# A change to a kernel

A Trainium2 kernel in Tile. Each change is traced through the code before it is run; then its result is given, and at the end why.

## The inputs

From the reference program:

~~~python
D_MODEL = 2048
BATCH = 1
SEQ = 512
DEPTH = 1
ATTN_WIDTH = D_MODEL // 2
HEAD_DIM_ATTN = 128
N_HEADS_ATTN = ATTN_WIDTH // HEAD_DIM_ATTN
DILATION_PATTERNS = ((128, 1), (512, 4), (2048, 16))
RET_WIDTH = D_MODEL // 2
N_HEADS_RET = 4
RET_V_DIM = RET_WIDTH // N_HEADS_RET
RET_QK_DIM = RET_V_DIM // 2
RET_CHUNK = 128
MIX_WIDTH = ATTN_WIDTH + RET_WIDTH
IN_SPLIT_SIZES = (ATTN_WIDTH, ATTN_WIDTH, ATTN_WIDTH, ATTN_WIDTH,
                  N_HEADS_RET * RET_QK_DIM, N_HEADS_RET * RET_QK_DIM, RET_WIDTH, RET_WIDTH)
IN_PROJ_WIDTH = sum(IN_SPLIT_SIZES)
IN_SPLIT_IDX = tuple(int(i) for i in np.cumsum(IN_SPLIT_SIZES)[:-1])
NORM_EPS = 1e-6
MASK_VALUE = -1e30
kernel_name = "hybrid_dilated_attn_retention_encoder"
_drawn_inputs = setup_inputs
def setup_inputs(seed: int = 0) -> dict:
    key = jax.random.key(seed)
    ks = jax.random.split(key, 10)
    f32 = jnp.float32
    x = jax.random.normal(ks[0], (BATCH, SEQ, D_MODEL), f32)
    c = jax.random.normal(ks[1], (BATCH, D_MODEL), f32)
    norm_gain = 1.0 + 0.02 * jax.random.normal(ks[2], (DEPTH, D_MODEL), f32)
    w_ada = 0.5 * D_MODEL ** -0.5 * jax.random.normal(ks[3], (DEPTH, D_MODEL, 3 * D_MODEL), f32)
    b_ada = 0.02 * jax.random.normal(ks[4], (DEPTH, 3 * D_MODEL), f32)
    w_in = D_MODEL ** -0.5 * jax.random.normal(ks[5], (DEPTH, D_MODEL, IN_PROJ_WIDTH), f32)
    w_out = MIX_WIDTH ** -0.5 * jax.random.normal(ks[6], (DEPTH, MIX_WIDTH, D_MODEL), f32)
    gamma = 1.0 - jnp.exp2(-5.0 - jnp.arange(N_HEADS_RET, dtype=f32))
    base_logit = jnp.log(gamma) - jnp.log1p(-gamma)
    ret_decay_logit_f = base_logit[None] + 0.1 * jax.random.normal(ks[7], (DEPTH, N_HEADS_RET), f32)
    ret_decay_logit_b = base_logit[None] + 0.1 * jax.random.normal(ks[8], (DEPTH, N_HEADS_RET), f32)
    final_gain = 1.0 + 0.02 * jax.random.normal(ks[9], (D_MODEL,), f32)
    return {"x": x, "c": c, "norm_gain": norm_gain, "w_ada": w_ada, "b_ada": b_ada,
            "w_in": w_in, "w_out": w_out, "ret_decay_logit_f": ret_decay_logit_f,
            "ret_decay_logit_b": ret_decay_logit_b, "final_gain": final_gain}
def setup_inputs(seed=0):
    import zlib
    import numpy as np
    out = dict(_drawn_inputs(seed))
    spreads = {}
    factors = {'norm_gain': 8.0, 'b_ada': 3.662, 'final_gain': 2.789}
    for name, (base, spread) in spreads.items():
        noise = np.random.default_rng([zlib.crc32(name.encode()), seed]).standard_normal(out[name].shape)
        drawn = base * np.exp(spread * noise) if base else spread * noise
        out[name] = __import__('jax').numpy.asarray(drawn.astype(out[name].dtype))
    for name, factor in factors.items():
        out[name] = (out[name] * factor).astype(out[name].dtype)
    return out
~~~

## The kernel

This version passes the check below. Parts that the changes do not touch are left out, as marked.

~~~python
import math
from contextlib import ExitStack
import concourse.bass as bass
import concourse.tile as tile
from concourse import mybir
from concourse.masks import make_identity
from concourse._compat import with_exitstack
F32 = mybir.dt.float32
F32R = mybir.dt.float32r
I32 = mybir.dt.int32
AF = mybir.ActivationFunctionType
ALU = mybir.AluOpType
AX = mybir.AxisListType
PSUM = bass.MemoryType.PSUM
P = 128
D = 2048
S = 512
NT = S // P
NK = D // P
HD = 128
N_HEADS_A = 8
N_HEADS_R = 4
RET_V = 256
EPS = 1e-6
SLOPES = [2.0 ** (-8.0 * (h + 1.0) / N_HEADS_A) for h in range(N_HEADS_A)]
SCALE = HD ** -0.5
MASK = -1e30
TW = 2 * S - P
OFF = S - P
OFF_QA, OFF_KA, OFF_VA, OFF_ZA = 0, 1024, 2048, 3072
OFF_QR, OFF_KR, OFF_VR, OFF_ZR = 4096, 4608, 5120, 6144
UC = 256
CHUNKS = [1, 2, 2, 3, 4, 4]
N_PERSIST = 2
COPIES = ["av", "av", "aa", "aa"]
ADA_AT = [(), (), (0,), (1, 2, 3)]
N_DVE = 3
ADA_SPAN = 0.5
TAB_SPAN = 16
WARM = 9
WARM2 = 1
SUM_MM = (1,)
LATE_AT = 7, 8
EV_FIRST = True
RT_AT = [0, 1, 1]
DG_AT = [2, 2, 1]
SP_AT = [3, 3, 2]
PE_SCALED = [(), (), (2, 3), ()]
LAG = 3
RAW, WB, LOOK, LEAD, EB, YB = 3, 3, 2, 4, 1, 22
GR = 2
GATE_RATE = 0.9
N_FIRST = 13
AR = 3
@with_exitstack
def trunk_kernel(ctx, tc, x, c, norm_gain, w_ada, b_ada, w_in, w_out, dec_f, dec_b, final_gain, out):
    nc = tc.nc
    x2, o2 = x[0], out[0]
    wi, wo, wa = w_in[0], w_out[0], w_ada[0]
    const = ctx.enter_context(tc.tile_pool(name="const", bufs=1))
    wp = ctx.enter_context(tc.tile_pool(name="wp", bufs=2))
    psP = ctx.enter_context(tc.tile_pool(name="psP", bufs=4, space=PSUM))
    psA = ctx.enter_context(tc.tile_pool(name="psA", bufs=3, space=PSUM))
    psM = ctx.enter_context(tc.tile_pool(name="psM", bufs=1, space=PSUM))
    small = ctx.enter_context(tc.tile_pool(name="small", bufs=8))
    def bank(pool, nm):
        return pool.tile([P, 512], F32, tag="b", name=nm)
    turn = [0]
    def bank4(nm):
        turn[0] += 1
        return bank(psA if turn[0] % 4 else psM, nm)
    def f32(ap):
        return ap.bitcast(F32)
    def raw_tile():
        return wp.tile([P, 1024], F32, tag="raw", name="raw", bufs=RAW)
    def rsqrt_mean(dst, ss, inv_n, n):
        ms = small.tile([P, 4], F32, tag="ms", name="ms")
        nc.vector.tensor_scalar(ms[:, :n], ss, inv_n, EPS, op0=ALU.mult, op1=ALU.add)
        nc.gpsimd.tensor_tensor(dst, ms[:, :n], mhalf[:, :n], op=ALU.pow)
    def mm3(o, lh, ll, rh, rl, start, stop, swap=False):
        nc.tensor.matmul(o, lh, rh, start=start, stop=False, skip_group_check=True)
        for a, b in ((ll, rh), (lh, rl)) if swap else ((lh, rl), (ll, rh)):
            nc.tensor.matmul(o, a, b, start=False, stop=stop and b is (rl if swap else rh), skip_group_check=True)
    c_row = const.tile([NK, P], F32, name="c_row")
    hp_scope = ExitStack()
    hp = hp_scope.enter_context(tc.tile_pool(name="hp", bufs=1, side="right"))
    hh = [hp.tile([P, S], F32R, name=f"hh{k}") for k in range(NK)]
    groups = [range(sum(CHUNKS[:i]), sum(CHUNKS[: i + 1])) for i in range(len(CHUNKS))]
    xt_tiles = [hp.tile([P, len(g), S], F32, tag=f"g{i}", name=f"xT{i}") for i, g in enumerate(groups) if i]
    xt_tiles.insert(0, None)
    xT = {k: xt_tiles[i][:, k - g[0], :] for i, g in enumerate(groups) if i for k in g}
    hl = [None] * NK
    xn_scope = ExitStack()
    aap = xn_scope.enter_context(tc.tile_pool(name="aap", bufs=2, side="right"))
    x_scope = ExitStack()
    xp = x_scope.enter_context(tc.tile_pool(name="xp", bufs=1, side="right"))
    raw0 = []
    bg_row = const.tile([48, P], F32, name="bg_row")
    for n in range(4):
        raw = aap.tile([P, 1024], F32, tag="araw" if n < AR else "aacc", name="araw", bufs=AR if n < AR else None)
        rv = raw.rearrange("p (a b f) -> p a b f", a=4, b=2)
        for b in range(2):
            nc.sync.dma_start(
                rv[:, :, b],
                wa[n * 4 * P : (n + 1) * 4 * P, b * D : b * D + P].rearrange("(a p) f -> p a f", p=P),
            )
            if n + b == 0:
                nc.sync.dma_start(c_row, c.rearrange("b (k p) -> (b k) p", p=P))
        raw0.append(rv)
        if n == 1:
            nc.sync.dma_start(bg_row[0:32, :], b_ada[:, 0 : 2 * D].rearrange("b (k p) -> (b k) p", p=P))
            nc.sync.dma_start(bg_row[32:48, :], norm_gain.rearrange("b (k p) -> (b k) p", p=P))
    ssx = const.tile([P, NT, 2], F32, name="ssx")
    rsx = const.tile([P, NT], F32, name="rsx")
    xn = []
    for t in range(NT):
        xt = xp.tile([P, D], F32, name=f"xt{t}")
        for h in range(2):
            hs = slice(h * 1024, (h + 1) * 1024)
            nc.sync.dma_start(xt[:, hs], x2[t * P : (t + 1) * P, hs])
        xn.append(xt)
    ident = const.tile([P, P], F32, name="ident")
    make_identity(nc, ident)
    ones = const.tile([P, P], F32, name="ones")
    nc.gpsimd.memset(ones, 1.0)
    mhalf = const.tile([P, 4], F32, name="mhalf")
    nc.gpsimd.memset(mhalf, -0.5)
    mln2 = const.tile([P, 1], F32, name="mln2")
# ... lines 129 to 131 left out
    ct = const.tile([P, NK], F32, name="ct")
    ce = const.tile([P, NK], F32, name="ce")
# ... lines 134 to 137 left out
    av = const.tile([P, NK], F32, name="av")
    sv = const.tile([P, NK], F32, name="sv")
    md = const.tile([P, 2 * NK], F32, name="md")
    pin = tc.keep_in_program_order
    marks = {}
    def after(ins, ref):
        tc.add_manual_dep(
            ins.ins,
            ref.ins.name,
            mybir.DependencyInfo(mybir.DependencyClass.NoSync, mybir.DependencyReason.DATA),
            reason="after",
        )
    def make_h(k, nk, k_first):
        tmp = aap.tile([P, S], F32, tag="ht", name="ht", bufs=4)
        a, b = av[:, k : k + 1], sv[:, k : k + 1]
        nc.scalar.activation(hh[k], xT[k], AF.Identity, scale=a, bias=b)
        if k_first == 1:
            nc.vector.tensor_scalar(tmp, xT[k], a, b, op0=ALU.mult, op1=ALU.add)
        else:
            nc.scalar.activation(tmp, xT[k], AF.Identity, scale=a, bias=b)
        tmps[k] = tmp
    def make_hl(k, nk, k_first):
        if k == k_first:
            i = [g[0] for g in groups].index(k)
            new = hp.tile([P, nk, S], F32R, tag=f"g{i}", name=f"hl{k}")
            for j in range(nk):
                hl[k + j] = new[:, j, :]
        nc.vector.tensor_tensor(hl[k], tmps[k], f32(hh[k]), op=ALU.subtract)
    tmps = {}
    def h_pieces(k0, nk):
        return [(lambda f=f, k=k: f(k, nk, k0)) for f in (make_h, make_hl) for k in range(k0, k0 + nk)]
    def ada_pieces(k0, nk):
        n = nk * P
        acc = aap.tile([P, 2, 4 * P], F32, tag="aacc", name="aacc")
        npc = max(1, 1024 // (2 * n))
        raws = {}
        def load(kr):
            raw = aap.tile([P, 1024], F32, tag="araw", name="araw", bufs=AR)
            rv = raw[:, : npc * 2 * n].rearrange("p (a b f) -> p a b f", a=npc, b=2)
            src = wa[kr * P : (kr + npc) * P, 0 : 2 * D].rearrange(
                "(a p) (b f) -> p a b f", p=P, b=2
            )[:, :, :, k0 * P : k0 * P + n]
            if npc == 1:
                nc.sync.dma_start(rv[:, 0], src[:, 0])
            else:
                for b in range(2):
                    nc.sync.dma_start(rv[:, :, b], src[:, :, b])
            raws[kr] = rv
        def add(kr):
            rv = raws[kr]
            for a in range(npc):
                if kr + a == 0:
                    first = nc.scalar.activation(acc[:, :, :n], rv[:, a], AF.Copy, scale=ct[:, 0:1])
                    if k0 == 1:
                        after(first, marks["hh"])
                else:
                    ins = nc.vector.scalar_tensor_tensor(
                        acc[:, :, :n], rv[:, a], ct[:, kr + a : kr + a + 1], acc[:, :, :n],
                        op0=ALU.mult, op1=ALU.add,
                    )
                    if k0 == 1 and kr + a == 1:
                        after(ins, marks["hl"])
        def sums():
            ks = slice(k0, k0 + nk)
            sl = slice(NK + k0, NK + k0 + nk)
            if k0 in SUM_MM:
                ps = bank(psM, "psm")
                for b in range(2):
                    for j in range(nk):
                        nc.tensor.matmul(
                            ps[:, b * nk + j : b * nk + j + 1], acc[:, b, j * P : (j + 1) * P], ones[:, 0:1],
                            start=b + j == 0, stop=b + j == nk, skip_group_check=True,
                        )
                nc.vector.tensor_tensor(sv[:, ks], ps[:, 0:nk], bg[:, ks], op=ALU.add)
                nc.vector.tensor_tensor(av[:, ks], ps[:, nk : 2 * nk], bg[:, sl], op=ALU.add)
                nc.vector.tensor_tensor(av[:, ks], av[:, ks], bg[:, 32 + k0 : 32 + k0 + nk], op=ALU.mult)
                return
            for b in range(2):
                if b == 0 or nk > 2:
                    ps = bank(psM, "psm")
                    o = 0
                for j in range(nk):
                    cs = slice(o + j * P, o + (j + 1) * P)
                    nc.tensor.transpose(ps[:, cs], acc[:, b, j * P : (j + 1) * P], ident)
                for j in range(nk):
                    junk = aap.tile([P, P], F32, tag="junk", name="junk")
                    col = b * NK + k0 + j
                    cs = slice(o + j * P, o + (j + 1) * P)
                    nc.scalar.activation(junk, ps[:, cs], AF.Identity, accum_out=md[:, col : col + 1])
                o += nk * P
            nc.vector.tensor_tensor(sv[:, ks], md[:, ks], bg[:, ks], op=ALU.add)
            sl = slice(NK + k0, NK + k0 + nk)
            nc.vector.tensor_tensor(av[:, ks], md[:, sl], bg[:, sl], op=ALU.add)
            nc.vector.tensor_tensor(av[:, ks], av[:, ks], bg[:, 32 + k0 : 32 + k0 + nk], op=ALU.mult)
        krs = list(range(0, NK, npc))
        def step(i):
            if i >= AR:
                add(krs[i - AR])
            if i < len(krs):
                load(krs[i])
        return (
            [(lambda i=i: step(i)) for i in range(len(krs) + AR)]
            + [sums]
            + h_pieces(k0, nk)
        )
    nc.tensor.transpose(ps0[:, 64:112], bg_row, ident[0:48, 0:48])
    bg = const.tile([P, 48], F32, name="bg")
    nc.vector.tensor_copy(bg, ps0[:, 64:112])
    nc.vector.tensor_scalar_add(bg[:, 16:32], bg[:, 16:32], 1.0)
    acc0 = [aap.tile([P, 2 * P], F32, tag="acc0", name="acc0") for _ in range(2)]
# ... lines 248 to 253 left out
    rsb = aap.tile([P, S], F32, name="rsb", bufs=1)
    def sums0():
        psa = bank(psA, "psa")
        for i in range(2):
            for b in range(2):
                nc.tensor.matmul(
                    psa[:, b : b + 1], acc0[i][:, b * P : (b + 1) * P], ones[:, 0:1],
                    start=i + b == 0, stop=i == 1, skip_group_check=True,
                )
        return psa
    def shift_scale0(psa):
        nc.vector.tensor_tensor(sv[:, 0:1], psa[:, 0:1], bg[:, 0:1], op=ALU.add)
        nc.vector.tensor_tensor(av[:, 0:1], psa[:, 1:2], bg[:, NK : NK + 1], op=ALU.add)
        nc.vector.tensor_tensor(av[:, 0:1], av[:, 0:1], bg[:, 32:33], op=ALU.mult)
    def squares(t, h):
        sq = xp.tile([P, 1024], F32, tag="sq", name="sq")
        v = xn[t][:, h * 1024 : (h + 1) * 1024]
        marks["sq"] = pin(nc.scalar.activation(sq, v, AF.Square, accum_out=ssx[:, t, h : h + 1]))
    mss = {}
    def half_root(t):
        ms = mss[t] = small.tile([P, 2], F32, tag="ms2", name="ms2", bufs=2)
        pin(nc.vector.tensor_scalar(ms[:, 0:1], ssx[:, t, 0:1], 1.0 / D, EPS, op0=ALU.mult, op1=ALU.add))
    def roots(t):
        if t not in mss:
            half_root(t)
        ms = mss[t]
        pin(
            nc.vector.scalar_tensor_tensor(
                ms[:, 1:2], ssx[:, t, 1:2], 1.0 / D, ms[:, 0:1], op0=ALU.mult, op1=ALU.add
            )
        )
        nc.gpsimd.tensor_tensor(rsx[:, t : t + 1], ms[:, 1:2], mhalf[:, 0:1], op=ALU.pow)
    def spread(t):
        spread1(t)
        spread2(t)
    dgs = {}
    psbs = {}
    def spread1(t):
        dg = dgs[t] = xp.tile([P, P], F32, tag="dg", name="dg", bufs=2)
        marks["dg"] = pin(nc.vector.tensor_scalar_mul(dg, ident, rsx[:, t : t + 1]))
    def spread2(t):
        psb = bank(psA, "psb")[:, 0:P]
        pin(nc.tensor.matmul(psb, ones, dgs[t], start=True, stop=True))
        psbs[t] = psb
    def spread3(t):
        pin(nc.vector.tensor_copy(rsb[:, t * P : (t + 1) * P], psbs[t]))
    psx = {}
    def turned(t, b):
        ps = psx[t, b] = bank(psP, "psx")
        for j in range(b == 0, 4):
            k = 4 * b + j
            pin(nc.tensor.transpose(ps[:, j * P : (j + 1) * P], xn[t][:, k * P : (k + 1) * P], ident))
    def turned_scaled(t, b):
        ps = psx[t, b] = bank(psP, "psx")
        for j in range(4):
            k = 4 * b + j
            pin(
                nc.tensor.matmul(
                    ps[:, j * P : (j + 1) * P], xn[t][:, k * P : (k + 1) * P], dgs[t], start=True, stop=True
                )
            )
    def pieces(b):
        for i, g in enumerate(groups):
            lo, hi = max(g[0], 4 * b), min(g[-1] + 1, 4 * b + 4)
            if 0 < lo < hi:
                yield i, g, lo, hi
    def evacuated(t, b):
        for i, g, lo, hi in pieces(b):
            dst = xt_tiles[i][:, lo - g[0] : hi - g[0], t * P : (t + 1) * P]
            src = psx[t, b][:, (lo - 4 * b) * P : (hi - 4 * b) * P].rearrange("p (k f) -> p k f", k=hi - lo)
            pin(nc.scalar.copy(dst, src))
    def scaled(t, b):
        rt = rsb[:, t * P : (t + 1) * P].rearrange("p (a f) -> p a f", a=1)
        for i, g, lo, hi in pieces(b):
            dst = xt_tiles[i][:, lo - g[0] : hi - g[0], t * P : (t + 1) * P]
            src = psx[t, b][:, (lo - 4 * b) * P : (hi - 4 * b) * P].rearrange("p (k f) -> p k f", k=hi - lo)
            pin(nc.vector.tensor_tensor(dst, src, rt.to_broadcast([P, hi - lo, P]), op=ALU.mult))
    def k0_part(t):
        o = psk3[:, 0:P] if t == 3 else psk[:, t * P : (t + 1) * P]
        pin(nc.tensor.matmul(o, xn[t][:, 0:P], dgs[t], start=True, stop=True))
    hl[0] = hp.tile([P, 1, S], F32R, tag="g0", name="hl0")[:, 0, :]
    tmp0 = aap.tile([P, S], F32, tag="ht", name="ht", bufs=4)
    def h0_sum(cols, src):
        a, b = av[:, 0:1], sv[:, 0:1]
        marks["hh"] = pin(nc.scalar.activation(hh[0][:, cols], src, AF.Identity, scale=a, bias=b))
        pin(nc.vector.tensor_scalar(tmp0[:, cols], src, a, b, op0=ALU.mult, op1=ALU.add))
    def h0_low(cols):
        marks["hl"] = pin(nc.vector.tensor_tensor(hl[0][:, cols], tmp0[:, cols], f32(hh[0][:, cols]), op=ALU.subtract))
    for _ in range(WARM):
        pin(nc.tensor.matmul(ps0[:, 128:256], ones, ident, start=True, stop=True))
    turned(0, 0)
    turned(0, 1)
    for _ in range(WARM2):
        pin(nc.tensor.matmul(ps0[:, 128:256], ones, ident, start=True, stop=True))
    turned(0, 3)
    for t in range(2):
        squares(t, 0)
        squares(t, 1)
    roots(0)
    psa = sums0()
    psk = bank(psA, "psk")
    spread1(0)
    shift_scale0(psa)
    spread2(0)
    k0_part(0)
    spread3(0)
    for t in range(2):
        turned_scaled(t, 2)
        evacuated(t, 2)
        squares(t + 2, 0)
        squares(t + 2, 1)
        scaled(t, 0)
        turned(t + 1, 0)
        half_root(t + 1)
        scaled(t, 1)
        turned(t + 1, 1)
        roots(t + 1)
        scaled(t, 3)
        if t == 0:
            turned(1, 3)
        spread1(t + 1)
        if t == 1:
            half_root(3)
        spread2(t + 1)
        k0_part(t + 1)
        spread3(t + 1)
    marks["conv1"] = [marks["sq"]]
    psk3 = bank(psM, "psk3")
    turned_scaled(2, 2)
    turned_scaled(2, 3)
    roots(3)
    scaled(2, 0)
    turned(3, 0)
    spread1(3)
    marks["conv1"].append(marks["dg"])
    k0_part(3)
    A, B = slice(0, 3 * P), slice(3 * P, S)
    if EV_FIRST:
        evacuated(2, 2)
    h0_sum(A, psk[:, A])
    scaled(2, 1)
    turned(3, 1)
    h0_sum(B, psk3[:, 0:P])
    h0_low(A)
    h0_low(B)
    spread2(3)
    if not EV_FIRST:
        evacuated(2, 2)
    turned(3, 2)
    evacuated(2, 3)
    turned(3, 3)
    spread3(3)
    scaled(3, 0)
    scaled(3, 1)
    late = [lambda b=b: scaled(3, b) for b in (2, 3)]
    x_scope.close()
    dlt = const.tile([P, TW], F32, name="dlt")
    lcn = const.tile([P, TW], F32, name="lcn")
    lg = const.tile([P, 8], F32, name="lg")
    nlg = const.tile([P, 8], F32, name="nlg")
    def table_pieces(scratch):
        V = nc.vector
# ... lines 416 to 418 left out
        def p0():
            nc.gpsimd.iota(ti, pattern=[[1, TW]], base=-OFF, channel_multiplier=-1)
            V.tensor_copy(dlt, ti)
            nc.scalar.activation(lcn, dlt, AF.Abs)
        def p1():
            V.tensor_single_scalar(t2, lcn, 256.0, op=ALU.is_le)
            V.tensor_single_scalar(lcn, lcn, 64.0, op=ALU.is_le)
        def p2():
            V.tensor_single_scalar(ti, ti, 15, op=ALU.bitwise_and)
            V.scalar_tensor_tensor(lcn, ti, 0.0, lcn, op0=ALU.is_equal, op1=ALU.add)
        def p3():
            V.tensor_single_scalar(ti, ti, 3, op=ALU.bitwise_and)
            V.scalar_tensor_tensor(t2, ti, 0.0, t2, op0=ALU.is_equal, op1=ALU.mult)
        def p4():
            V.tensor_tensor(lcn, lcn, t2, op=ALU.add)
            V.tensor_scalar(t2, lcn, 2.0, math.log(2.0), op0=ALU.is_equal, op1=ALU.mult)
        def p5():
            V.tensor_scalar(tf, lcn, 3.0, math.log(3.0), op0=ALU.is_equal, op1=ALU.mult)
            V.tensor_tensor(t2, t2, tf, op=ALU.add)
        def p6():
            V.tensor_scalar(tf, lcn, 0.0, MASK, op0=ALU.is_equal, op1=ALU.mult)
            V.tensor_tensor(lcn, t2, tf, op=ALU.add)
        def p7():
            dec = pools["w"].tile([P, 8], F32, name="dec")
            nc.sync.dma_start(dec[:, 0:4], dec_f[0:1, :].to_broadcast([P, 4]))
            nc.sync.dma_start(dec[:, 4:8], dec_b[0:1, :].to_broadcast([P, 4]))
            e8 = small.tile([P, 8], F32, tag="e8", name="e8", bufs=1)
            z8 = small.tile([P, 8], F32, tag="z8", name="z8", bufs=1)
            q8 = small.tile([P, 8], F32, tag="q8", name="q8", bufs=1)
# ... lines 448 to 462 left out
    yp = ctx.enter_context(tc.tile_pool(name="yp", bufs=YB))
    ytiles = [None] * NK
    def y_new(k):
        ytiles[k] = yp.tile([P, S], F32, tag="y", name=f"y{k}")
        return ytiles[k]
# ... lines 468 to 470 left out
    def conv(src, n):
        hi = wp.tile([P, 512], F32R, tag="whi", name="whi", bufs=WB)
        lo = wp.tile([P, 512], F32R, tag="wlo", name="wlo", bufs=WB)
        dh, dl = hi[:, :n], lo[:, :n]
        if len(src.shape) == 3:
            dh = dh.rearrange("p (k f) -> p k f", k=src.shape[1])
            dl = dl.rearrange("p (k f) -> p k f", k=src.shape[1])
# ... lines 478 to 483 left out
        elif marks["conv"] < 4:
            after(c1, marks["hh"])
            after(c2, marks["hl"])
        return hi, lo
    def shared_conv(c0s, k0, nk):
        m = len(c0s)
        lo_c = min(c0s)
        st = {}
        def ld():
            if "raw" not in st:
                raw = raw_tile()
                rv = raw[:, : nk * m * UC].rearrange("p (k f) -> p k f", k=nk)
                nc.sync.dma_start(
                    rv,
                    wi[k0 * P : (k0 + nk) * P, lo_c : lo_c + m * UC].rearrange("(k p) f -> p k f", p=P),
                )
                st["raw"] = rv
        def cv(j):
            off = (c0s[j] - lo_c) // UC
            if nk == 1:
                if off // 2 not in st:
                    a, b = off // 2 * 512, min(off // 2 * 512 + 512, m * UC)
                    st[off // 2] = conv(st["raw"][:, 0, a:b], b - a)
                w = st[off // 2]
                o = off % 2 * UC
                return w[0][:, o : o + UC], w[1][:, o : o + UC]
            return conv(st["raw"][:, :, off * UC : (off + 1) * UC], nk * UC)
        return [(ld, lambda j=j: cv(j)) for j in range(m)]
    def run_queue():
        while queue:
            f = queue.pop(0)
            if f is None:
                return
            f()
    loaded = []
    def feed(item):
        if item is not None:
            if item["load"]:
                item["load"]()
            loaded.append(item)
        if len(loaded) > (LEAD if item is not None else 0):
            it = loaded.pop(0)
            pending.append((it, it["conv"]()))
        if len(pending) > (LOOK if item is not None else 0):
            flush_one()
    def flush_one():
        item, wt = pending.pop(0)
        item["mm"](wt)
        if not hold_queue:
            run_queue()
    def flush():
        while loaded or pending:
            feed(None)
    def unit_items(mode, c0, k0, nk, pss, start, stop, post, cvf=None):
        items = []
        hold = {}
# ... lines 540 to 542 left out
            def ld(a=a):
                m = min(4, nk - a)
                raw = raw_tile()
                nc.sync.dma_start(
                    raw[:, : m * UC].rearrange("p (k f) -> p k f", k=m),
                    wi[(k0 + a) * P : (k0 + a + m) * P, c0 : c0 + UC].rearrange(
                        "(k p) f -> p k f", p=P
                    ),
                )
                hold["raw", a] = raw
            def cv(a=a, kk=kk):
                return conv(hold["raw", a // 4 * 4][:, (a % 4) * UC : (a % 4 + len(kk)) * UC], len(kk) * UC)
# ... lines 555 to 582 left out
    cur = {}
    def split(hi, lo, src, scale=1.0):
        nc.scalar.activation(hi, src, AF.Copy, scale=scale)
        if scale == 1.0:
            nc.vector.tensor_tensor(lo, src, f32(hi), op=ALU.subtract)
        else:
            nc.vector.scalar_tensor_tensor(lo, src, scale, f32(hi), op0=ALU.mult, op1=ALU.subtract)
    def ev_split(key, scale, g):
        def ev(srcs):
            for i in range(2):
                h = pools["w"].tile([P, 512], F32R, tag=f"{key}h{i}", name=f"{key}h{i}", bufs=1)
                l = pools["w"].tile([P, 512], F32R, tag=f"{key}l{i}", name=f"{key}l{i}", bufs=1)
                split(h, l, srcs[i], scale)
                cur[f"{key}h{i}", g], cur[f"{key}l{i}", g] = h, l
        return ev
    spare = {}
    def ev_v(g, alt=False):
        def ev(srcs):
            if alt:
                if "v" not in spare:
                    spare["v"] = [yp.tile([P, 512], F32R, tag="y", name=f"vx{i}") for i in range(4)]
                h, l = spare["v"][:2], spare["v"][2:]
            else:
                h = [pools["w"].tile([P, 512], F32R, tag=f"vh{i}", name=f"vh{i}", bufs=1) for i in range(2)]
                l = [pools["w"].tile([P, 512], F32R, tag=f"vl{i}", name=f"vl{i}", bufs=1) for i in range(2)]
            for i in range(2):
                split(h[i], l[i], srcs[i])
            cur["vh", g], cur["vl", g] = h, l
        return ev
    def vpart(v, j, es=slice(0, UC)):
        return v[j // 2][:, j % 2 * UC : (j % 2 + 1) * UC][:, es]
    def ev_z(g, alt=False):
        def ev(srcs):
            if alt and "g" not in spare:
                spare["g"] = [yp.tile([P, 512], F32, tag="y", name=f"gx{i}") for i in range(2)]
            for i in range(2):
                if alt:
                    s = spare["g"][i]
                else:
                    s = pools["w"].tile([P, 512], F32, tag=f"g{i}", name=f"g{i}", bufs=1)
                e = pools["w"].tile([P, 512], F32, tag="e", name="e", bufs=EB)
# ... lines 624 to 630 left out
    def pair_units(g):
        return {
            "q": ("T", OFF_QA + g * UC, ev_split("q", SCALE, g)),
            "k": ("T", OFF_KA + g * UC, ev_split("k", 1.0, g)),
            "v": ("N", OFF_VA + g * UC, ev_v(g)),
            "z": ("T", OFF_ZA + g * UC, ev_z(g)),
        }
    def attention(hd, i2):
        st = {}
        def begin():
            for n in ("qh", "ql", "kh", "kl", "g"):
                st[n] = cur[f"{n}{i2}", hd // 2]
            st["vh"], st["vl"] = cur["vh", hd // 2], cur["vl", hd // 2]
            wk = pools["w"]
            ad = wk.tile([P, TW], F32, tag="tab", name="ad", bufs=1)
            nc.scalar.activation(ad, dlt, AF.Abs, scale=SLOPES[hd])
            nc.vector.tensor_tensor(ad, lcn, ad, op=ALU.subtract)
            st["ad"] = ad
            st["pth"] = wk.tile([P, NT, S], F32R, tag="pth", name="pth", bufs=1)
            st["ptl"] = wk.tile([P, NT, S], F32R, tag="ptl", name="ptl", bufs=1)
        def scores(tiles):
            wk = pools["w"]
            pts = []
            for i in tiles:
                qs = slice(i * P, (i + 1) * P)
                sp = bank4("sp")
                mm3(sp, st["qh"][:, qs], st["ql"][:, qs], st["kh"], st["kl"], True, True)
                pt = wk.tile([P, S], F32, tag="p", name="pt", bufs=2)
                nm = small.tile([P, 1], F32, tag="nm", name="nm")
                den = small.tile([P, 1], F32, tag="den", name="den")
                nc.vector.tensor_tensor_reduce(
                    pt, sp, st["ad"][:, OFF - P * i : OFF - P * i + S], -1.0, 3.0e38, ALU.add, ALU.min, nm
                )
                nc.scalar.activation(pt, pt, AF.Exp, scale=-1.0, bias=nm, accum_out=den)
                pts.append((pt, den))
            for pt, den in pts:
                nc.vector.reciprocal(den, den)
                nc.vector.tensor_scalar_mul(pt, pt, den)
            st["p"] = list(zip(tiles, pts))
        def trans():
            for i, (pt, den) in st["p"]:
                qs = slice(i * P, (i + 1) * P)
                tp_ = bank4("tp")
                for j in range(NT):
                    nc.tensor.transpose(tp_[:, j * P : (j + 1) * P], pt[:, j * P : (j + 1) * P], ident)
                tv = tp_.rearrange("p (j t) -> p j t", j=NT)
                nc.scalar.copy(st["pth"][:, :, qs], tv)
                nc.vector.tensor_tensor(
                    st["ptl"][:, :, qs], tv, f32(st["pth"][:, :, qs]), op=ALU.subtract
                )
        def pv():
            op = bank4("op")
            es = slice(i2 * P, (i2 + 1) * P)
            for j in range(NT):
                mm3(
                    op, vpart(st["vh"], j, es), vpart(st["vl"], j, es),
                    st["pth"][:, j, :], st["ptl"][:, j, :], j == 0, j == NT - 1,
                )
            nc.vector.tensor_tensor(y_new(hd), op, st["g"], op=ALU.mult)
        return [
            begin, lambda: scores((0, 1)), None, None, trans, lambda: scores((2, 3)), None, None,
            trans, None, None, pv, None,
        ]
    def retention(r, i2, part="all"):
        st = {}
        def begin():
            for n in ("qh", "ql", "kh", "kl"):
                st[n] = cur[f"{n}{i2}", 10 + r // 2]
            st["vh"], st["vl"] = cur["vh", 20 + r], cur["vl", 20 + r]
            wk = pools["w"]
            dt = wk.tile([P, TW], F32, tag="tab", name="dt", bufs=1)
            nc.vector.tensor_scalar_mul(dt, dlt, lg[:, r : r + 1])
            nc.vector.scalar_tensor_tensor(
                dt, dlt, nlg[:, 4 + r : 5 + r], dt, op0=ALU.mult, op1=ALU.min
            )
            nc.scalar.activation(dt, dt, AF.Exp)
            nc.vector.scalar_tensor_tensor(dt, dlt, 0.0, dt, op0=ALU.is_equal, op1=ALU.add)
            st["dt"] = dt
            st["pth"] = wk.tile([P, NT, S], F32R, tag="pth", name="pth", bufs=1)
            st["ptl"] = wk.tile([P, NT, S], F32R, tag="ptl", name="ptl", bufs=1)
            st["ss"] = small.tile([P, 4], F32, tag="ss", name="ss")
            st["ops"] = []
        def scores(tiles):
            wk = pools["w"]
            for j in tiles:
                js = slice(j * P, (j + 1) * P)
                sp = bank4("sp")
                mm3(sp, st["kh"][:, js], st["kl"][:, js], st["qh"], st["ql"], True, True)
                pt = wk.tile([P, S], F32, tag="p", name="pt", bufs=2)
                nc.vector.tensor_tensor(pt, sp, st["dt"][:, OFF - P * j : OFF - P * j + S], op=ALU.mult)
                nc.scalar.copy(st["pth"][:, j, :], pt)
                nc.vector.tensor_tensor(st["ptl"][:, j, :], pt, f32(st["pth"][:, j, :]), op=ALU.subtract)
        def pv(b):
            op = bank4("op")
            st["ops"].append(op)
            for i in (2 * b, 2 * b + 1):
                o = op[:, (i % 2) * RET_V : (i % 2 + 1) * RET_V]
                ts = slice(i * P, (i + 1) * P)
                for j in range(NT):
                    mm3(
                        o, st["pth"][:, j, ts], st["ptl"][:, j, ts], vpart(st["vh"], j), vpart(st["vl"], j),
                        j == 0 and i % 2 == 0, j == NT - 1,
                    )
            for i in (2 * b, 2 * b + 1):
                o = op[:, (i % 2) * RET_V : (i % 2 + 1) * RET_V]
                sc = pools["w"].tile([P, RET_V], F32, tag="yn", name="sc", bufs=2)
                nc.scalar.activation(sc, o, AF.Square, accum_out=st["ss"][:, i : i + 1])
            if b == 1:
                st["rs"] = small.tile([P, 4], F32, tag="rs", name="rs")
                rsqrt_mean(st["rs"], st["ss"], 1.0 / RET_V, 4)
        def fin():
            tps = [bank4("tp") for _ in range(2)]
            for i in range(NT):
                o = st["ops"][i // 2][:, (i % 2) * RET_V : (i % 2 + 1) * RET_V]
                gsrc = cur[f"g{i // 2}", 20 + r][:, (i % 2) * RET_V : (i % 2 + 1) * RET_V]
                yn = pools["w"].tile([P, RET_V], F32, tag="yn", name="yn", bufs=2)
# ... lines 747 to 759 left out
        first = [
            begin, lambda: scores((0, 1)), None, lambda: scores((2, 3)), None, None,
            lambda: pv(0), None, lambda: pv(1), None,
        ]
        return first, [fin, None]
    def heads(g):
        return attention(2 * g, 0) + attention(2 * g + 1, 1)
    pu = [pair_units(g) for g in range(4)]
    ph1 = [pu[g][n] for g in range(4) for n in "qkvz"][:N_FIRST]
    NU = len(ph1)
# ... lines 770 to 773 left out
    GROUPS = [[0], [1]] + [list(range(i, NU, 4)) for i in (2, 3, 4, 5)]
    ORDER = [u for g in GROUPS for u in g]
    for u in range(N_PERSIST, NU):
        accs[u] = [yp.tile([P, 512], F32, tag="y", name=f"acc{u}_{i}") for i in range(2)]
    wk_scope = ExitStack()
    k0 = 0
    agenda = {}
    fed = 0
    for i, f in zip(LATE_AT, late):
        agenda.setdefault(i, []).append(f)
    def plan(fs, start, span):
        for i, f in enumerate(fs):
            agenda.setdefault(start + (i * span) // len(fs), []).append(f)
    def open_wk():
        xn_scope.close()
        pools["w"] = wk_scope.enter_context(tc.tile_pool(name="wk", bufs=1))
        tabs = pools["w"].tile([P, NT * S], F32, tag="pth", name="tabs", bufs=1)
        plan(table_pieces(tabs), fed + 1, TAB_SPAN)
    def feed_next(item):
        nonlocal fed
        feed(item)
        fed += 1
        for f in agenda.pop(fed - 1, ()):
            f()
    for ci, nk in enumerate(CHUNKS):
        lastc = ci == len(CHUNKS) - 1
        items = []
        order = ORDER
        if (len(CHUNKS) - 1 - ci) % 2:
            order = order[::-1]
        if lastc:
            order = list(range(NU))
        cvs = {}
        if nk <= 2:
            for g in GROUPS:
                per = 4 // nk
                for i in range(0, len(g), per):
                    part = g[i : i + per]
                    for u, f in zip(part, shared_conv([ph1[u][1] for u in part], k0, nk)):
                        cvs[u] = f
        loose = [u for u in order if u >= N_PERSIST]
        kept, keep_now = keep_now, {} if lastc else {loose[-1]: None}
        for u in order:
            mode, c0, ev = ph1[u]
            def post(ps, u=u, ev=ev, lastc=lastc, keep_now=keep_now):
# ... lines 819 to 821 left out
                if u >= N_PERSIST:
                    for i in range(2):
                        if u not in begun:
                            nc.scalar.copy(accs[u][i], ps[i])
                        else:
# ... lines 827 to 836 left out
            if u < N_PERSIST:
                pss = lambda u=u: persist[u]
                start, stop = ci == 0, lastc
            elif u in kept:
                pss = lambda u=u, kept=kept: kept[u]
                start, stop = False, u not in keep_now
            else:
                pss = lambda: [bank(psA, "pw") for _ in range(2)]
                start, stop = True, u not in keep_now
            items += unit_items(mode, c0, k0, nk, pss, start, stop, post, cvs.get(u))
        if not lastc:
            n2 = CHUNKS[ci + 1]
            nxt = []
            for i in range(0, n2, 4):
                nxt += ada_pieces(k0 + nk + i, min(4, n2 - i))
            before_last = ci == len(CHUNKS) - 2
            span = int(len(items) * ADA_SPAN) if before_last else len(items)
            plan(nxt, fed + LAG, span)
            if before_last:
                agenda.setdefault(fed + LAG + span, []).append(open_wk)
        for it in items:
            feed_next(it)
        k0 += nk
    def gate_pieces(h):
        st = {}
        gs = slice(2 * D + h * 512, 2 * D + (h + 1) * 512)
        def load(kr):
            raws[h * NK + kr] = pools["w"].tile([P, 512], F32, tag="graw", name="graw", bufs=GR)
            GQ.dma_start(raws[h * NK + kr], wa[kr * P : (kr + 1) * P, gs])
        def add(kr):
            raw = raws[h * NK + kr]
            if kr == 0:
                st["acc"] = pools["w"].tile([P, 512], F32, tag="gacc", name="gacc", bufs=1)
                nc.vector.tensor_scalar_mul(st["acc"], raw, ct[:, 0:1])
            else:
                nc.vector.scalar_tensor_tensor(
                    st["acc"], raw, ct[:, kr : kr + 1], st["acc"], op0=ALU.mult, op1=ALU.add
                )
        def total():
            row = pools["w"].tile([1, 512], F32, tag="grow", name="grow", bufs=1)
            nc.sync.dma_start(row, b_ada[0:1, gs])
            ps = bank4("psg")[0:1, :]
            nc.tensor.matmul(ps, ones[:, 0:1], st["acc"], start=True, stop=True)
            nc.vector.tensor_tensor(row, row, ps, op=ALU.add)
            nc.sync.dma_start(grow_d[0:1, h * 512 : (h + 1) * 512], row)
        return load, add, total
    dramp = ctx.enter_context(tc.tile_pool(name="dramp", bufs=1, space=bass.MemoryType.DRAM))
    grow_d = dramp.tile([1, D], F32, name="grow_d")
    raws = {}
    GQ = nc.sync
    gate = []
    gp = [gate_pieces(h) for h in range(4)]
    for n in range(4 * NK + GR):
        def step(n=n):
            if n >= GR:
                gp[(n - GR) // NK][1]((n - GR) % NK)
            if n < 4 * NK:
                gp[n // NK][0](n % NK)
        gate.append(step)
        if n >= GR and (n - GR) % NK == NK - 1:
            gate.extend([None, gp[(n - GR) // NK][2]])
    gcount = [0]
    n_gate = len(gate)
    def some_gate(due):
        gcount[0] += 1
        while gate and (due is None or gcount[0] * GATE_RATE >= n_gate - len(gate)):
            f = gate.pop(0)
            if f is not None:
                f()
            if due is not None:
                break
    held = []
    def whole(mode, c0, post):
        def pss():
            while len(held) > 1:
                f = queue.pop(0)
                if f is not None:
                    f()
            held.append(c0)
            return [bank(psP, "pp") for _ in range(2)]
        for it in unit_items(mode, c0, 0, NK, pss, True, True, post):
            feed_next(it)
            if c0 >= OFF_QR:
                some_gate(True)
    def run_unit(unit, after=()):
        mode, c0, ev = unit
        def post(ps):
            def evac():
                ev(ps)
                held.pop(0)
            queue.append(evac)
            queue.extend(after)
        whole(mode, c0, post)
    rest = [pu[g][n] for g in range(4) for n in "qkvz"][N_FIRST:]
    for i, u in enumerate(rest):
        run_unit(u, heads(3) if i == len(rest) - 1 else ())
    rq = [("T", OFF_QR + i * UC, ev_split("q", 1.0, 10 + i)) for i in range(2)]
    rk = [("T", OFF_KR + i * UC, ev_split("k", SCALE, 10 + i)) for i in range(2)]
    rv = [("N", OFF_VR + i * UC, ev_v(20 + i, i % 2 == 1)) for i in range(4)]
    rz = [("N", OFF_ZR + i * UC, ev_z(20 + i, i % 2 == 1)) for i in range(4)]
    ra = [retention(r, r % 2) for r in range(4)]
    run_unit(rv[0])
    run_unit(rz[0])
# ... lines 940 to 945 left out
    run_unit(rk[1], ra[2][0])
    run_unit(rz[2], [None, None] + ra[2][1])
    run_unit(rv[3], ra[3][0])
    run_unit(rz[3], ra[3][1])
    def out_items(c0, n, pss, post):
        items = []
        hold = {}
        per = 1024 // n
        for k in range(0, NK, 512 // n):
            kk = list(range(k, k + 512 // n))
            def ld(kk=kk):
                raw = raw_tile()
                nc.sync.dma_start(
                    raw.rearrange("p (k f) -> p k f", k=per),
                    wo[kk[0] * P : (kk[0] + per) * P, c0 : c0 + n].rearrange("(k p) f -> p k f", p=P),
                )
                hold["raw", kk[0]] = raw
            def cv(kk=kk):
                return conv(hold["raw", kk[0] // per * per][:, (kk[0] % per) * n : (kk[0] % per) * n + 512], 512)
            def mm(wt, kk=kk):
                if "ps" not in hold:
                    hold["ps"] = pss()
                wh = wt[0].rearrange("p (k f) -> p k f", f=n)
                wl = wt[1].rearrange("p (k f) -> p k f", f=n)
                for t in range(NT):
                    ts = slice(t * P, (t + 1) * P)
                    for j, k in enumerate(kk):
                        o, st_ = hold["ps"][t]
                        mm3(
                            o, yh[k][:, ts], yl[k][:, ts], wh[:, j, :], wl[:, j, :],
                            k == 0 and st_, k == NK - 1,
                        )
                if kk[-1] == NK - 1:
                    post([o for o, _ in hold["ps"]])
            items.append({"load": ld if kk[0] % per == 0 else None, "conv": cv, "mm": mm})
        return items
    def post_g(dg, outs):
        for t in range(NT):
            queue.extend([lambda t=t: finish(t, dg * 512, 512, outs[t], dg), None])
    def ysplit(k):
        nc.scalar.copy(yh[k], ytiles[k])
        nc.vector.tensor_tensor(yl[k], ytiles[k], f32(yh[k]), op=ALU.subtract)
    some_gate(None)
    g0 = out_items(0, 512, lambda: [(bank(psP, "po"), True) for _ in range(NT)], lambda o: post_g(0, o))
    nf = LEAD + LOOK
    for n, it in enumerate(g0[:nf]):
        hold_queue = n == nf - 1
        feed(it)
# ... lines 994 to 997 left out
    opA = ctx.enter_context(tc.tile_pool(name="opA", bufs=1, side="right"))
    for k in range(NK):
        hi = opA.tile([P, S], F32R, name=f"yh{k}")
        lo = opA.tile([P, S], F32R, name=f"yl{k}")
# ... lines 1002 to 1007 left out
    def first(wt):
        mm_first(wt)
        yh[0], yl[0] = y0
# ... lines 1011 to 1024 left out
    opB = ctx.enter_context(tc.tile_pool(name="opB", bufs=1))
    res = []
    for t in range(NT):
        res.append(opB.tile([P, D], F32, name=f"res{t}"))
    fbc = opB.tile([P, D], F32, name="fbc")
    gbc = opB.tile([P, D], F32, name="gbc")
    ssf = opB.tile([P, NT, 5], F32, name="ssf")
    sst = opB.tile([P, NT], F32, name="sst")
    rsf = opB.tile([P, NT], F32, name="rsf")
    def columns(g):
        cs = slice(g * 512, (g + 1) * 512)
        fg = final_gain.rearrange("(a d) -> a d", a=1)
        return (
            [lambda: nc.sync.dma_start(gbc[:, cs], grow_d[0:1, cs].to_broadcast([P, 512]))]
            + [lambda t=t: nc.sync.dma_start(res[t][:, cs], x2[t * P : (t + 1) * P, cs]) for t in range(NT)]
            + [lambda: nc.sync.dma_start(fbc[:, cs], fg[0:1, cs].to_broadcast([P, 512]))]
        )
    def finish(t, c0, n, ps, slot):
        cs = slice(c0, c0 + n)
        tmp = opB.tile([P, 512], F32, tag="otmp", name="otmp", bufs=2)
# ... lines 1045 to 1056 left out
        if slot == 4:
            ms = small.tile([P, 4], F32, tag="ms", name="ms")
# ... lines 1059 to 1063 left out
    def store(t):
        for j in range(4):
            v = res[t][:, j * 512 : (j + 1) * 512]
            if j == 1:
                nc.scalar.activation(v, v, AF.Copy, scale=rsf[:, t : t + 1])
            else:
                nc.vector.tensor_scalar_mul(v, v, rsf[:, t : t + 1])
            (nc.scalar if j % 2 else nc.sync).dma_start(o2[t * P : (t + 1) * P, j * 512 : (j + 1) * 512], v)
    def run_items(items, side):
        done = 0
        for n, it in enumerate(items):
            feed(it)
            upto = min(len(side), (len(side) * (n + 1) + len(items) - 1) // len(items))
            for f in side[done:upto]:
                f()
            done = upto
    side = [lambda k=k: ysplit(k) for k in [*range(ny, NK), 0]] + columns(0)
    def last_load(k, i):
# ... lines 1082 to 1088 left out
        raw = hold_ll["raw"]
        hi = yp.tile([P, 512], F32R, tag="y", name="lhi")
        lo = yp.tile([P, 512], F32R, tag="y", name="llo")
# ... lines 1092 to 1108 left out
    def halves():
        b = [bank4("po") for _ in range(2)]
        return [(b[t // 2][:, (t % 2) * 256 : (t % 2 + 1) * 256], t % 2 == 0) for t in range(NT)]
    def post3(outs):
        for t in range(NT):
            queue.extend([lambda t=t: finish(t, 1536, 256, outs[t], 3), None])
# ... lines 1115 to 1126 left out
_INS = ["x", "c", "norm_gain", "w_ada", "b_ada", "w_in", "w_out",
        "ret_decay_logit_f", "ret_decay_logit_b", "final_gain"]
def kernel(**inputs):
# ... lines 1130 to 1136 left out
    for name in _INS:
        a = _np.ascontiguousarray(inputs[name])
        arrays[f"in_{name}_dram"] = a
        args.append(nc.dram_tensor(f"in_{name}_dram", a.shape, _mybir.dt.from_np(a.dtype), kind="ExternalInput").ap())
    args.append(nc.dram_tensor("out_0_dram", (1, S, D), F32, kind="ExternalOutput").ap())
# ... lines 1142 to 1146 left out
~~~

## The check

Each version is built for the chip and then run in the instruction-level simulator with its race detector on. The run must end, and the outputs must be finite and agree with the reference within bounds. A version can fail by a data race, a semaphore race, a deadlock, NaN or inf, wrong values, a read of memory that it has not written, or a refusal by the build. The simulator fills memory that was never written with NaN and refuses most reads of bytes that still belong to an earlier tile. Tile gives a tile its slot at its first write; tiles of one tag take their slots in the order in which the code first writes them, while other ready work may be reordered; a deadlock over slots is found when the kernel is built.

## Change 1, to the kernel above

~~~diff
--- before.py
+++ after.py
@@ -30,7 +30,7 @@
 OFF_QA, OFF_KA, OFF_VA, OFF_ZA = 0, 1024, 2048, 3072
 OFF_QR, OFF_KR, OFF_VR, OFF_ZR = 4096, 4608, 5120, 6144
 UC = 256
-CHUNKS = [1, 2, 2, 3, 4, 4]
+CHUNKS = [1, 2, 3, 4, 4, 2]
 N_PERSIST = 2
 COPIES = ["av", "av", "aa", "aa"]
 ADA_AT = [(), (), (0,), (1, 2, 3)]
@@ -41,6 +41,8 @@
 WARM2 = 1
 SUM_MM = (1,)
 LATE_AT = 7, 8
+SPANS = [1.0]
+LAG0 = 3
 EV_FIRST = True
 RT_AT = [0, 1, 1]
 DG_AT = [2, 2, 1]
@@ -850,8 +852,8 @@
             for i in range(0, n2, 4):
                 nxt += ada_pieces(k0 + nk + i, min(4, n2 - i))
             before_last = ci == len(CHUNKS) - 2
-            span = int(len(items) * ADA_SPAN) if before_last else len(items)
-            plan(nxt, fed + LAG, span)
+            span = int(len(items) * (SPANS[ci] if ci < len(SPANS) else ADA_SPAN if before_last else 1.0))
+            plan(nxt, fed + (LAG0 if ci == 0 else LAG), span)
             if before_last:
                 agenda.setdefault(fed + LAG + span, []).append(open_wk)
         for it in items:
~~~

### Trace

1. Hunks.
- Hunk 1: `CHUNKS` becomes [1,2,3,4,4,2], sum still 16. Touches `groups`, hp tags g1..g5, `ada_pieces`, `shared_conv`, agenda indices, SBUF lifetimes of hp, aap, wk.
- Hunk 2: new constants `SPANS`, `LAG0`.
- Hunk 3: `span` and start of `plan(nxt, ...)`.

2. Hunk 3. For ci=0, span = int(len·1.0), start fed+3. For ci=4, `ADA_SPAN`; otherwise 1.0. `open_wk` stays at `fed + LAG + span`. Numerically identical to the old lines.

3. Groups: {0}, {1,2}, {3,4,5}, {6..9}, {10..13}, {14,15}. hp total: 16 hh + g0 + 15 blocks of 2 KiB, 64 KiB as before. `make_hl` finds `k_first` 1, 3, 6, 10, 14 among the group starts; `hl` [P,nk,S] matches `xT{i}` in size. `pieces(b)`: b=0 gives 1-2 and 3; b=1 gives 4-5, 6-7; b=2 gives 8-9, 10-11; b=3 gives 12-13, 14-15. Every k from 1 to 15 is written.

4. `ada_pieces` calls: (1,2), (3,3), (6,4), (10,4), (14,2). nk=3: n=384, npc=1, 768 ≤ 1024 columns, `acc[:, :, :384]` within 512. `sums` for (14,2): one psM bank, b=0 columns 0-255, b=1 columns 256-511; `md` columns 14, 15, 30, 31; `bg[:, 46:48]` in range. `SUM_MM` still meets k0=1, nk=2.

5. Weights in the last chunk. nk=2 now takes `shared_conv` with per=2. GROUPS for NU=13: [0], [1], [2,6,10], [3,7,11], [4,8,12], [5,9]. Pair [2,6]: c0 2048, 2304, raw 2·2·256 = 1024 columns; adjacent columns, `off` 0 and 1. In range.

6. Does `order = list(range(NU))` suit shared loads? Previously the last chunk had nk=4 and no sharing. Now u=2 loads raw for 2 and 6; 3 for 3,7; 4 for 4,8; 5 for 5,9; 0, 1, 10, 11, 12 load alone. Tag "raw" has RAW=3 slots. One item per unit is assumed for nk=2 (`unit_items` is partly left out, as are `conv` and `post`). Loads: R0, R1 free after their conversions; R(2,6), R(3,7), R(4,8) then fill the three slots until cv6, cv7, cv8. R(5,9) needs a slot, so it waits for cv6.

7. Does cv6 depend on R(5,9)? `conv` allocates "whi"/"wlo" with WB=3, written in code order: cv0..cv5, cv6. First writes of one tag keep code order, so cv6's whi follows cv5's whi. cv5 reads R(5,9). R(5,9) waits for a free raw slot; raw tiles of the tag are also first written in code order, so the three live ones are R(2,6), R(3,7), R(4,8), released only after cv6, cv7, cv8. Each of these follows cv5. Cycle: cv5 → R(5,9) → release of R(2,6) → cv6 → cv5. Splitting a unit into more items would not alter it, since the order of units holds.

8. Why earlier chunks escape. With `ORDER` = 0,1,2,6,10,3,7,11,4,8,12,5,9 or its reverse, partners are adjacent: chunk 1 (parity (5−1)%2=0, forward) converts 2, 6, then 10; each raw is released within two items. Chunk 0, per=4, loads 768 columns for [2,6,10], again adjacent. Only `if lastc: order = list(range(NU))` separates partners by four units, and the condition `if nk <= 2` has no exclusion for `lastc`. Items come with `cvs.get(u)` passed as `cvf`, so the shared loads are in use.

9. Agenda timing. `late` at items 7, 8 writes xT for k=8..15 long before chunks 3 and 4 are prepared. `kept` handover: chunk 4 is reversed ((5−4)%2=1), last loose unit 2, which is the first loose unit of the last chunk; as before. `open_wk` falls at mid chunk 4 plus 3; the (14,2) pieces are planned at indices below fed+3+span, before `xn_scope.close()`. The shorter last chunk shifts table pieces (TAB_SPAN 16) no later relative to `heads`: `open_wk` at about 26·0.5+3=16 of chunk 4, ten items left plus thirteen, so 23 > 17 covers the tables.

10. Space: pool sizes are unchanged in aap, wp and hp; no refusal for space arises from the printed lines.

11. Weighing. The slot cycle of step 7 needs four shared raw tiles live at once with three slots, and holds on every schedule given code-order first writes of "raw" and "whi". It would be found when the kernel is built, ahead of any simulated fault. No earlier assertion is visible in the printed lines. The forecast is a deadlock over slots.

Verdict before the run: it deadlocks (chance of passing: 6 in 100).

### Result

The version deadlocked.

~~~text
DeadlockException: Deadlock detected!
Tile ad_3322 (needed by I-3323, InstActivation from kernel.py::648) is waiting for a slot of tag 'tab' of pool 'wk' (bufs=1); all of that tag's slots are held by ad_3053.
Tile grow_5742 (needed by I-5743, InstDMACopy from kernel.py::879) is waiting for a slot of tag 'grow' (without tag= or offset=, a tile's tag is its name) of pool 'wk' (bufs=1); all of that tag's slots are held by grow_5175.
Tile raw_2880 (needed by I-2881, InstDMACopy from kernel.py::498) is waiting for a slot of tag 'raw' (without tag= or offset=, a tile's tag is its name) of pool 'wp' (bufs=3); all of that tag's slots are held by raw_2822, raw_2842, raw_2860.
Tile gacc_5201 (needed by I-5202, InstTensorScalarPtr from kernel.py::872) is waiting for a slot of tag 'gacc' (without tag= or offset=, a tile's tag is its name) of pool 'wk' (bufs=1); all of that tag's slots are held by gacc_4388.
Tile graw_5203 (needed by I-5204, InstDMACopy from kernel.py::867) is waiting for a slot of tag 'graw' (without tag= or offset=, a tile's tag is its name) of pool 'wk' (bufs=2); all of that tag's slots are held by graw_5017, graw_5065.
Tile qh0_3544 (needed by I-3546, InstActivation from kernel.py::587) is waiting for a slot of tag 'qh0' (without tag= or offset=, a tile's tag is its name) of pool 'wk' (bufs=1); all of that tag's slots are held by qh0_2914.
Tile qh1_3548 (needed by I-3550, InstActivation from kernel.py::587) is waiting for a slot of tag 'qh1' (without tag= or offset=, a tile's tag is its name) of pool 'wk' (bufs=1); all of that tag's slots are held by qh1_2918.
If the tiles on a line above must be live at the same time, raise bufs= for their tag or give some of them another tag.
  line 1144, in kernel: with _tile.TileContext(nc) as tc:
~~~

## Trying a fix

Steps 7 and 8 found it: raw_2822, raw_2842 and raw_2860 are the shared loads of pairs (2,6), (3,7), (4,8), and raw_2880 is that of (5,9). The wk lines are likely backlog. Excluding the last chunk from sharing keeps its unit order.

~~~diff
--- before.py
+++ after.py
@@ -807,5 +807,5 @@
             order = list(range(NU))
         cvs = {}
-        if nk <= 2:
+        if nk <= 2 and not lastc:
             for g in GROUPS:
                 per = 4 // nk
~~~

Each last-chunk unit now loads its own raw tile of 512 columns and converts it in load order, so no conversion waits for a later load. With LEAD = 4, loads run ahead of three slots, yet each waits only for earlier conversions. Tables end by item F+33, F being the first item of chunk 4; heads(0) starts no earlier than F+35. Space is unchanged. The left-out lines of unit_items remain the main risk. Chance of passing: 87 in 100.

The patched version passed the check.

The pass bears out the cause: with the last chunk unshared, the slot cycle is gone. The patch cures the fault and keeps every line of the change, giving up only the sharing in the last chunk: 13 raw loads in place of 9. Another place is the `lastc` order, if partners were fed adjacently; that is untested. The line that the message gives for raw_2880, kernel.py::498, is the load in `shared_conv`; which pair each raw number belongs to is inferred, and item counts guess at left-out lines. The patched version was not run on a chip.

## Why change 1 failed

The deciding rule is the check's: tiles of one tag are first written in the order in which the code writes them. A load may run ahead of its free slot, as long as the conversion that frees the slot does not come behind one that reads the waiting load.

The lines that clash stand in the passing kernel too. There the last chunk has nk=4 and shares nothing, and shared chunks run `ORDER` or its reverse, with partners adjacent.

On a chip. The build stops while the instructions are being ordered, so no program exists and nothing reaches a chip.

The trace in hindsight. Steps 7 and 8 decided it. Step 9's "ten items left plus thirteen" is false: `open_wk` runs after item 16 of 26, counted from 0, so nine remain. Its "no later relative to `heads`" is false too: chunk 4 keeps nk=4, so `open_wk` stands as far from the last chunk as before, while the last chunk is shorter, which leaves the table pieces less lead. Steps 6, 8 (`cvf`) and 9 rested on left-out lines of `unit_items`. The pass of the patched version shows that the shorter lead and the space do suffice there.

To carry over. When a chunk size moves so that a chunk newly takes the shared-load path, check the order in which that chunk feeds its units, and count, in the order of the conversions, how many raw tiles stand between their first and their last conversion at once, against the tag's bufs. Loads that only run ahead of their first conversion do not count: the patched version has them too.
